# A change to a kernel

A Trainium2 kernel in raw Bass. Each change is traced through the code before it is run; then its result is given, and at the end why.

## The inputs

From the reference program:

~~~python
D_MODEL = 1024
BATCH = 1
SEQ = 256
DEPTH = 1
CHUNK = 64
N_MEM = 256
EPS = 1e-6
NEG_INF = -1e30
N_NORMS = 6
BRANCH_DIM = D_MODEL // 2
N_BRANCH = 3
HEAD_DIM = 64
A_Q_HEADS = BRANCH_DIM // HEAD_DIM
A_KV_HEADS = 2
A_GROUP = A_Q_HEADS // A_KV_HEADS
A_Q_DIM = A_Q_HEADS * HEAD_DIM
A_KV_DIM = A_KV_HEADS * HEAD_DIM
WINDOW = 128
WINDOW_CHUNKS = WINDOW // CHUNK
ATT_BLOCK = 128
SGU_CHUNK = 128
SGU_GROUPS = 4
SGU_DIM = BRANCH_DIM
SGU_GROUP_DIM = SGU_DIM // SGU_GROUPS
POOL_WINDOWS = (2, 4, 8, 16)
POOL_GROUPS = 4
POOL_DIM = BRANCH_DIM
POOL_GROUP_DIM = POOL_DIM // POOL_GROUPS
IN_SIZES = (A_Q_DIM, A_KV_DIM, A_KV_DIM, SGU_DIM, SGU_DIM, POOL_DIM, N_BRANCH * D_MODEL)
IN_DIM = A_Q_DIM + 2 * A_KV_DIM + 2 * SGU_DIM + POOL_DIM + N_BRANCH * D_MODEL
MEM_HEADS = 4
MEM_HEAD_DIM = 128
MEM_DIM = MEM_HEADS * MEM_HEAD_DIM
D_FF = 4 * D_MODEL
DEPTH_2 = 2
N_A = DEPTH_2 // 2
N_B = DEPTH_2 - N_A
N_HEADS = D_MODEL // HEAD_DIM
N_META = 16
BLOCK = 128
CONV_WIDTH = 3
def setup_inputs(seed=0):
    out = dict(first_inputs(seed))
    for name, value in second_inputs(seed + 1).items():
        if name != "x":
            out[name + "_2"] = value
    return out
def setup_inputs(seed=0):
    import zlib
    import numpy as np
    out = dict(_drawn_inputs(seed))
    spreads = {}
    factors = {'attn_sinks': 8.0,
     'norm_mix_g_2': 5.196,
     'norm_ffn_g_2': 4.959,
     'ffn_conv_b_2': 8.0,
     'rw_w1_2': 8.0,
     'rw_w2_2': 8.0,
     'rw_a0_2': 4.356,
     'rw_a1_2': 4.645,
     'rw_a2_2': 4.725,
     'rw_lnx_g_2': 64.0,
     'rw_lnx_b_2': 64.0,
     'kv_norm_g_2': 26.658,
     'final_norm_g_2': 8.082}
    for name, (base, spread) in spreads.items():
        noise = np.random.default_rng([zlib.crc32(name.encode()), seed]).standard_normal(out[name].shape)
        drawn = base * np.exp(spread * noise) if base else spread * noise
        out[name] = __import__('jax').numpy.asarray(drawn.astype(out[name].dtype))
    for name, factor in factors.items():
        out[name] = (out[name] * factor).astype(out[name].dtype)
    return out
~~~

## The kernel

This version passes the check below. Parts that the changes do not touch are left out, as marked.

~~~python
from contextlib import ExitStack
from dataclasses import dataclass
import numpy as np
import concourse.bass as bass
from concourse import mybir
ALU = mybir.AluOpType
ACT = mybir.ActivationFunctionType
F32 = mybir.dt.float32
AX_X = mybir.AxisListType.X
P = 128
D = 1024
KT = D // P
S = 256
META = 16
L = S + META
RING = 8
BLK = 8 * P
EPS = 1e-6
GN_EPS = 64e-5
# ... lines 20 to 46 left out
N_COLS = _n
# ... lines 48 to 84 left out
    at, n = {}, 0
    for k, v in parts.items():
        at[k] = (n, n + v.shape[1])
# ... lines 88 to 90 left out
N_CONSTS = CONST_AT["stick_mask"][0]
class Chain:
    def __init__(self, eng, sem):
        self.eng, self.sem, self.n, self.loop = eng, sem, 0, None
# ... lines 95 to 99 left out
        self.loop, self.per, self.base = index, per, self.n
# ... lines 101 to 105 left out
        self.sem, self.names, self.next = sem, names.split(), 0
# ... lines 107 to 110 left out
    def wait(self, eng, name, it=None):
        n = self.names.index(name) + 1
        eng.wait_ge(self.sem, n if it is None else it * len(self.names) + n)
class Steps:
    def __init__(self, sem, steps):
        self.sem, self.at, n = sem, {}, 0
        for step in steps.split():
            name, count = step.split(":")
            self.at[name], n = n, n + int(count)
    def wait(self, eng, name, n=1):
        eng.wait_ge(self.sem, self.at[name] + n)
# ... lines 122 to 155 left out
        self.t, self.width, self.at = tensor, width, 0
# ... lines 157 to 168 left out
def program(nc, stream, x_t, mem_t, meta_t, cols_d, consts_d, sinks_d, ws_t, b_sp, w_pool,
            w1_d, a1_d, g1_d, w2_d, a2_d, g2_d, out_t):
    with ExitStack() as ctx:
        def sem(name):
            return ctx.enter_context(nc.semaphore(name))
        ring = ctx.enter_context(nc.sbuf_tensor("ring", [P, RING, BLK], F32))
# ... lines 175 to 178 left out
        rs = ctx.enter_context(nc.sbuf_tensor("rs", [P, L], F32))
        width = (212863 // 4) - (RING * BLK + N_CONSTS + N_COLS + KT * L + 64 + L) - 16
        width -= width % 8
        arena = ctx.enter_context(nc.sbuf_tensor("arena", [P, width], F32))
        ps = ctx.enter_context(nc.psum_tensor("ps", [P, 8, 512], F32))
        def const(name, rows=P):
            a, b = CONST_AT[name]
            return consts[0:rows, a:b]
# ... lines 187 to 193 left out
        ident = const("ident")
        xr = res[:, :, META:L]
        one = Space(arena, width)
# ... lines 197 to 246 left out
        landed = [sem(f"landed{i}") for i in range(RING)]
# ... lines 248 to 259 left out
        arms_pe = Steps(sem("arms_pe"), "sgu_turned:1 pool_out:1 sgu_out:2 att_out:2")
        arms_dve = Steps(sem("arms_dve"), "sgu_normed:1 sgu_turned_copied:1 yb_done:1 ya_done:2")
# ... lines 262 to 265 left out
        tail_act = Steps(sem("tail_act"), "out:16 hm:12 mem_v:1 ym_sq0:2 ym_scaled0:1 ym_sq1a:1 hf0:8 ym_sq1:1 ym_scaled1:1 hf1:8 hf_sq:2")
        tail_dve = Steps(sem("tail_dve"), "out_added:1 res_out:4 hm_added:1 mem_turned:2 mem_done:1 "
                                          "ym_taken01:2 ym_added0:1 ym_taken2:1 res_ym0:2 ym_taken3:1 ym_added1:1 "
                                          "res_ym1:2 hf_added:1")
        tail_pe = Steps(sem("tail_pe"), "queries:4 ym_ready:2 hf_summed:1")
# ... lines 271 to 296 left out
        for name, y, sums in (("gate", Seven(FIRST["in"] + 18, P, [4], (0, 2), TIGHT, 0, GATES, 0, True), 1),
                              ("upq", Seven(FIRST["up"], P, [4], (3, 0), WIDE_UP, UH // 2, FF // 2, -UH, True), 1),
                              ("down", Seven(FIRST["down"], P, [4] * 4, (4, 0), SPLIT, 0, 4, 0, True), 4),
                              ("rw_k", Seven(FIRST["rw_k"], T2, [4], (0, 4), WIDE, 0, 4, GB, True), 1),
                              ("rw_o", Seven(FIRST["rw_o"], T2, [4], (0, 4), SPLIT, 1, 4, GB, True), 1),
                              ("ffa_up", Seven(FIRST["ffa_up"], T2, [4], (0, 4), CHAIN, 1, F2, GB, True, CHAINED), 2),
# ... lines 303 to 312 left out
        def product_at(y, i, p, more=1):
            bank, at = y.place[p]
# ... lines 315 to 319 left out
        def arrived(eng, b, it=None):
            v = 16 * (b // RING + 1)
            eng.wait_ge(landed[b % RING], v if it is None else it * 16 + v)
        two = Space(arena, width)
        ar = two.take(2, KT, L)
        bk = two.take(2, KT, L)
        kkn, r_y = ar[:, 0], ar[:, 1]
# ... lines 327 to 330 left out
        s16a, s16b = two.take(L), two.take(L)
# ... lines 332 to 334 left out
        two.at = 4 * KT * L
        twa, twa_back, tg1_first, tg0 = two.take(L), two.take(L), two.take(L), s16b
        two.at = lora_at
# ... lines 338 to 345 left out
        two.at = lora_at
        cum = two.take(KT, L)
        turned_bk = bk.rearrange("p s q t -> p (s q t)").rearrange("p (q m) -> p q m", q=KT)
        xo, y_sq = bk[:, 0], bk[:, 1]
# ... lines 350 to 361 left out
        two.at = lora_at + KT * (64 + 64 + 160) + 4 * D + 4 * KT * L
        en = two.take(KT, L)
        dec = two.take(KT, NC)
        two.at = chunk_at
# ... lines 366 to 372 left out
        two.at = lw_at
        tm = [two.take(KT * CH) for _ in range(2)]
        ysb = [two.take(KT * CH) for _ in range(2)]
        assert two.at <= lw_at + KT * L
        three = Space(arena, width)
# ... lines 378 to 384 left out
        at = KT * L * 3 + 4 * L + F2 * L
        XSUM["ffn"] = [arena[:, at + n * F2 // 2 * (L // 2):at + (n + 1) * F2 // 2 * (L // 2)].rearrange(
            "p (k t) -> p k t", k=F2 // 2) for n in range(3)]
        at += 3 * F2 // 2 * (L // 2)
        WSUM["ffn"] = [arena[:, at + 2048 * n:at + 2048 * (n + 1)].rearrange("p (n k m) -> p n k m", n=4, k=4)
                       for n in range(2)]
        assert at + 4096 <= KT * L * 7 + 4 * L + F2 * L
        act2_at = KT * L * 2 + 4 * L
        act2_4 = arena[:, act2_at:act2_at + F2 * L].rearrange("p (k b t) -> p k b t", k=F2 // 2, b=2)
        at = KT * L * 7 + 4 * L + F2 * L
        QUADS["ffn"] = [arena[:, at + 2 * L * n:at + 2 * L * (n + 1)].rearrange("p (n t) -> p n t", n=4)
# ... lines 396 to 401 left out
        at = three.at
        square_w = [arena[:, at + 2048 * n:at + 2048 * (n + 1)].rearrange("p (n k m) -> p n k m", n=4, k=4)
                    for n in range(2)]
        at += 4096
        square_x = [[arena[:, at + (4 * b + n) * 4 * T2:at + (4 * b + n + 1) * 4 * T2].rearrange("p (k t) -> p k t", k=4)
                     for n in range(4)] for b in range(2)]
        at += 32 * T2
        square_q = [arena[:, at + 4 * T2 * n:at + 4 * T2 * (n + 1)].rearrange("p (n t) -> p n t", n=4)
                    for n in range(2)]
        assert at + 8 * T2 <= width
        for n, (name, x) in enumerate((("rw_o", xo), ("sb_k", hf), ("sb_q", hq[:, :, K0:L]), ("sb_o", compact(oT)),
# ... lines 413 to 416 left out
        hf_scaled = {"ffa": arena[:, at:at + KT * L].rearrange("p (n t) -> p n t", n=KT),
                     "ffb": arena[:, at:at + KT * L2].rearrange("p (n t) -> p n t", n=KT)}
        SCALED = {name + "_up": x.rearrange("p (k b) t -> p k b t", b=2) for name, x in hf_scaled.items()}
        at += KT * L
        XSUM_SCALED = [arena[:, at + n * 4 * T2:at + (n + 1) * 4 * T2].rearrange("p (k t) -> p k t", k=4)
                       for n in range(4)]
        assert at + 16 * T2 <= width
        partial_kept = sem("partial_sums_kept")
        SRC["gate"] = SRC["upq"] = h.rearrange("p (k b) t -> p k b t", b=2)
        XSUM["upq"] = [arena[:, y1_at + 512 * n:y1_at + 512 * (n + 1)].rearrange("p (k t) -> p k t", k=4)
                      for n in range(4)]
        WSUM["upq"] = [arena[:, a:a + 2048].rearrange("p (n k m) -> p n k m", n=4, k=4)
# ... lines 429 to 431 left out
        WSUM["gate"] = [arena[:, a:a + 2048].rearrange("p (n k m) -> p n k m", n=4, k=4)
                        for a in (gates_at + 24 * S + 24 * P, keys_at)]
        QUADS["gate"] = [arena[:, a:a + 1024].rearrange("p (n t) -> p n t", n=8) for a in (lora_at, lora_at + 1024)]
        QUADS["upq"] = [arena[:, a:a + 1024].rearrange("p (n t) -> p n t", n=8) for a in (tmp_at, tmp_at + 1024)]
        assert keys_at + 2048 + S + 2048 <= tmp_at and tmp_at + 2048 <= width and y1_at + 2048 <= keys_at
# ... lines 437 to 439 left out
        WSUM["rw_k"] = [arena[:, a:a + 2048].rearrange("p (n k m) -> p n k m", n=4, k=4)
                        for a in (5 * KT * L, chunk_at)]
        QUADS["rw_k"] = [arena[:, a:a + 4 * T2].rearrange("p (n t) -> p n t", n=4)
# ... lines 443 to 449 left out
        four = Space(arena, width)
        four.at = KT * L
# ... lines 452 to 455 left out
        assert four.at <= KT * L * 2 + 4 * L + F2 * L
        ZC = [0, L2, L2 + L - P]
        stick_mask = const("from_head")[:, 0:ZW]
# ... lines 459 to 466 left out
        ld_l = sem("ld_lora")
        mixed, mix_part, gated = sem("mixed"), sem("mixed_slices"), sem("gated")
        lora_mm, head_mm = sem("lora_mm"), sem("head_mm")
        pe2 = Marks(sem("time_mix_pe"), "wa heads_turned g1_parts g1 kk_sum")
        act2m = Marks(sem("time_mix_act"), "tw heads_kept g1_parts_kept tg tg1 tg1_moved kk_squared kk_root")
# ... lines 472 to 478 stand in the diff
        PART_A, PART_B = slice(0, TA), slice(TA, L)
# ... lines 480 to 493 stand in the diff
            t0 = 0 if c == 0 else META + CH * (c - 1)
            return t0, META if c == 0 else CH
        def levels_of(c):
            return LEVELS[:3] if c == 0 else LEVELS
        gram_ready, gram_masked = sem("gram_ready"), sem("gram_masked")
# ... lines 499 to 502 left out
        def past(c, more):
            return sum(len(levels_of(d)) + more for d in range(c % 2, c, 2))
        def head_rows_of(x, half, of_head):
            return x[HALF[half], of_head:KT:2]
# ... lines 507 to 526 left out
        def second_tensor(pe, mm, tiles, total):
            def squares_at(i):
# ... lines 529 to 532 left out
                for k in (2 * i, 2 * i + 1):
                    last = mm(gps(6), const("mean"), xm[0][:, k, :], k == 0, k == KT - 1)
# ... lines 535 to 544 left out
            for i in range(1, 4):
                last = squares_at(i)
            last.then_inc(summed, 1)
            for i in range(1, 4):
                last = lora_now_and_back(i)
# ... lines 550 to 556 stand in the diff
                for n in range(4):
                    b = FIRST["rw_r"] + n
                    if i == 0:
                        arrived(pe, b)
                    for k in (2 * i, 2 * i + 1):
                        last = mm(gps(n), ring[:, b % RING, k * P:(k + 1) * P], xm[0][:, k, :], k == 0, k == KT - 1)
# ... lines 563 to 572 left out
            for n in range(2):
                last = mm(ps[0:32, 7, 0:L], const("ident64")[:, 32 * n:32 * n + 32], tg1_first, n == 0, n == 1)
# ... lines 575 to 581 left out
            def lora_out(j, bank, freed, w, src, w_b=None, src_b=None):
                n = j % 8
                pe.wait_ge(*freed)
                last = mm(gps(bank), w[:, n * P:(n + 1) * P], src, True, w_b is None)
                if w_b is not None:
                    last = mm(gps(bank), w_b[:, n * P:(n + 1) * P], src_b, False, True)
                last.then_inc(lora_mm, 1)
            for n in range(4, KT):
# ... lines 590 to 592 left out
                for j in (2 * n - 8, 2 * n - 7):
                    pe.wait_ge(ev["lora"], 2 * j + 2)
                    for at, w in ((0, w2s), (1, a2s)):
                        r = slice(64 * at, 64 * at + 64)
# ... lines 597 to 603 left out
            def value_block(n, at, freed):
# ... lines 605 to 608 left out
                lora_out(16 + n, beside(at) if n < 5 else at, freed, g2s, tg0[:, :], g2t, tg1)
# ... lines 610 to 612 left out
            for n in range(KT):
                last = mm(ps[head_rows(n, 32), beside(1), 0:L], to_heads(n), xx[:, n, :], n < 4, n >= 4)
# ... lines 615 to 618 left out
            def spread_kk(n, slot, freed):
                pe.wait_ge(*freed)
                mm(gps(beside(slot)), const("from_head")[head_rows(n), n * P:(n + 1) * P], s16a[head_rows(n), :]
# ... lines 622 to 629 left out
            for n in range(KT):
                if n < 3:
                    pe.wait_ge(ev["exp_kk"], 6 + n)
                elif n == 3:
                    pe.wait_ge(ev["lora"], GB + 21)
                else:
# ... lines 636 to 661 stand in the diff
                pe.wait_ge(sq_added, i + 1)
                at = slice(K0 if i >= 2 else 0, L)
                mm(gps(bank, L - at.start), const("mean"), sqb[:, 0, at], True, False)
                pe.wait_ge(res_sq, 8 * i + 8)
                mm(gps(bank, L - at.start), const("mean"), sqb[:, 7, at], False, True).then_inc(summed, 1)
            def ffn(name, i, before):
# ... lines 668 to 670 left out
                for m in range(F2):
                    if m in CHAINED:
# ... lines 673 to 675 left out
                        continue
                    for s in (2 * m, 2 * m + 1):
# ... lines 678 to 683 left out
                        for k in range(KT):
# ... lines 685 to 687 left out
                            last = mm(gps(3 + 4 * (s % 2), L - at.start), ring[:, b % RING, k * P:(k + 1) * P],
# ... lines 689 to 715 left out
        def seven_products(pe, mm, name, second=None, only=None, within=None):
# ... lines 717 to 725 left out
            for i in y.pairs() if only is None else (only,):
# ... lines 727 to 730 left out
                for g, n in enumerate(y.groups):
# ... lines 732 to 756 left out
                    for p in () if y.chained else order_of:
                        if p in (6, 7, 3):
                            pe.wait_ge(w_summed, done + {6: 2, 7: 3, 3: 4}[p])
                        bank = y.place[p][0]
                        for l in range(n):
                            last = mm(product_at(y, i, p), w_of[p][:, l, :], x_of[p][:, 4 * g + l, :],
                                      g == 0 and l == 0 and p == lead[bank],
                                      g == len(y.groups) - 1 and l == n - 1 and p == end[bank])
# ... lines 765 to 801 left out
        def x_sums(link, tt, name, at=slice(None), scaled=False, count=True):
# ... lines 803 to 810 left out
        def seven_vector(dve, tt, name, quads, then=None, ready=1):
# ... lines 812 to 821 left out
        def chunk_tensor(pe, mm, value):
# ... lines 823 to 849 left out
            def flip(c):
# ... lines 851 to 853 left out
                for n, (q, p) in enumerate(heads):
                    r = HALF[q % 2]
                    last = mm(ps[r, 2 * (c % 2), at(q, p)], tmt[c][r, at(q, p)], const("ident64")[r, :],
# ... lines 857 to 878 left out
            def turn(c):
# ... lines 880 to 884 left out
                if c < NC - 1:
                    for q in range(KT):
                        out = ps[:, 6 + q // 4, (q % 4) * P:(q % 4 + 1) * P]
                        if c:
                            last = nc.tensor.transpose(out, bk_pair(q, c), ident)
                        else:
                            for slot in range(2):
                                last = mm(out[HALF[slot], :], bk_first(q, slot), ident)
# ... lines 893 to 895 left out
                for q in range(KT):
                    last = mm(ps[HALF[1 - q % 2], 5, q // 2 * P:(q // 2 + 1) * P], vv[:, q, toks(c)], ident)
                last.then_inc(turned, 1)
            def rhs_at(q):
                return slice(q // 2 * CH, (q // 2 + 1) * CH)
# ... lines 901 to 939 left out
                    out = ps[HALF[p], 5, q * CH:q * CH + w]
                    u_and_v, weights = uv[c % 2][:, q, p, :], gram[c][:, q, p, CH:CH + w]
                    last = add_on(out, u_and_v, weights) if c else mm(out, u_and_v, weights)
                last.then_inc(o_ready, 1)
            def centre_a(i):
# ... lines 945 to 953 stand in the diff
            pe.wait_ge(ev["lora"], GB + 21)
            grams(0)
            value(6)
            pe.wait_ge(ev["lora"], GB + 22)
            flip(0)
# ... lines 959 to 1037 left out
            turn(4)
            pe.wait_ge(t_turned[0], past(4, 0) + len(levels_of(4)))
            centre_a(2)
            centre_a(3)
            keys(4)
# ... lines 1043 to 1065 stand in the diff
        def value_tile(pe, mm, j, k0=0, k1=KT):
            b = value_block(j)
            if k0 == 0:
                arrived(pe, b)
                if j >= 2:
                    pe.wait_ge(ev["sb_v"], j - 1)
            for k in range(k0, k1):
                last = mm(ps[:, 3 - j % 2, 0:L], ring[:, b % RING, k * P:(k + 1) * P], hf[:, k, :], k == 0, k == KT - 1)
            if k1 == KT:
                last.then_inc(used, 1)
        def z_products(pe, mm, u):
            if u >= 1:
                pe.wait_ge(k_zr, u)
            for i in range(3):
                for p in range(2):
                    r = slice(64 * p, 64 * p + 64)
# ... lines 1082 to 1084 left out
        def turn_values(pe, u):
# ... lines 1086 to 1088 left out
            for n in range(3):
                last = nc.tensor.transpose(ps[:, 7, n * P:(n + 1) * P], vT[:, u, KEYS[n]:KEYS[n] + P], ident)
            last.then_inc(k_vt, 1)
        def stick_tensor(pe, mm, t):
# ... lines 1093 to 1096 left out
            if 0 <= u < KT:
# ... lines 1098 to 1100 left out
                for e in range(2):
                    mm(ps[:, 4 + e, 0:ZW], const("after"), ll[b][:, e, :], True, False)
                    mm(ps[:, 4 + e, LATER:ZC[1]], const("ones"), ll[b][:, e, ZC[1]:ZC[2]], False, False)
                    tails = ps[:, 4 + e, LATER:ZC[2]].rearrange("p (a b) -> p a b", a=2)[:, :, P:L - P]
                    last = mm(tails, const("ones"), over(ll[b][:, e, ZC[2]:ZW], 2), False, True)
# ... lines 1106 to 1110 left out
            if 0 <= u < KT:
# ... lines 1112 to 1122 left out
                for i in range(3):
                    for p in range(2):
                        r = slice(64 * p, 64 * p + 64)
# ... lines 1126 to 1128 left out
        def load_lora(act):
            for dst, src in ((wa_now[:, :, 0:64], w1_d), (wa_now[:, :, 64:P], a1_d), (g1s, g1_d), (w2s[0:64, :], w2_d), (a2s[64:P, :], a2_d),
                             (g2s, g2_d[0:P, :]), (g2t[0:32, :], g2_d[P:160, :])):
                act.dma_start(dst, src).then_inc(ld_l, 16)
        def second_scalar(act, link, f, root):
            cp = nc.scalar.copy
# ... lines 1135 to 1138 left out
                for k in (2 * i, 2 * i + 1):
                    last = f(hnp[:, k, 1:L + 1], res[:, k, :], ACT.Copy, scale=col("mix_g", k))
                last.then_inc(hn_raw, 1)
            root(6, L, which=9)
            dve2.wait(act, "wa_summed")
# ... lines 1144 to 1150 stand in the diff
            pe2.wait(act, "g1")
            act2m.reach(f(tg0, ps[:, 6, 0:L], ACT.Sigmoid), "tg")
            act2m.reach(f(tg1_first[0:32, :], ps[0:32, 7, 0:L], ACT.Sigmoid), "tg1")
            def lora_kept(j, bank):
                act.wait_ge(lora_mm, j + 1)
                if j < 16:
                    n = j // 2
                    ins = f((bb if j % 2 else lw)[:, n, :], gps(bank), ACT.Sigmoid, bias=col("a0" if j % 2 else "w0", n))
                else:
                    ins = cp(gg[:, j - 16, :], gps(bank))
                ins.then_inc(ev["lora"], 1)
            def value_kept(n):
                act.wait_ge(used, FIRST["rw_v"] + n + 1)
                cp(vv[:, n, :], gps(n % GB)).then_inc(ev["rw_v"], 1)
# ... lines 1165 to 1174 left out
            act2m.reach(cp(tg1[0:32, :], tg1_first[0:32, :]), "tg1_moved")
# ... lines 1176 to 1182 left out
            act2m.reach(f(s16a, s16a, ACT.Sqrt), "kk_root")
# ... lines 1184 to 1186 left out
            for n in range(KT):
                act.wait_ge(head_mm, KT + n + 1)
                cp(hnp[:, n, 0:L], gps(4 + (14 + n) % GB)).then_inc(ev["exp_rk"], 1)
# ... lines 1190 to 1241 left out
        def chunk_scalar(act, last_value):
            f, cp = nc.scalar.activation, nc.scalar.copy
            def turn(c):
                if c < NC - 1:
# ... lines 1246 to 1248 left out
                    for n in range(2):
                        src = ps[:, 6 + n, :].rearrange("p (q a j) -> p q a j", q=KT // 2, a=2)
                        dst = low[c % 2][:, 4 * n:4 * n + 4, :, :]
                        if c:
                            ins = cp(dst, src)
                        else:
                            ins = f(dst, src, ACT.Copy, scale=const("meta_rows")[:, 0:1])
# ... lines 1256 to 1259 left out
                for half in range(2):
                    cp(head_rows_of(uv[c % 2], half, 1 - half),
                       ps[HALF[half], 5, :].rearrange("p (i a j) -> p i a j", i=KT // 2, a=2)).then_inc(v_copied, 1)
            def keep(c, m=1):
                li = LEVELS.index(m) + 1 if m > 1 else 0
                act.wait_ge(u_ready[c % 2], past(c, 1) + li + 1)
                cp(tm[c % 2], ps[:, 2 * (c % 2), :]).then_inc(t_kept[c % 2], 1)
            def rhs(c):
# ... lines 1268 to 1270 left out
                cp(rhs_, ps[:, 6:8, 0:KT // 2 * CH]).then_inc(rhs_done, 1)
            def upper(c):
                act.wait_ge(uu_ready, c + 1)
                cp(head_rows_of(uv[c % 2], 1, 1), ps[HALF[1], 4, :].rearrange("p (i a j) -> p i a j", i=KT // 2, a=2)
                   ).then_inc(u_upper, 1)
            def answer(c):
                t0, w = span_of(c)
                act.wait_ge(o_ready, c + 1)
                cp(ar[:, 1, :, t0:t0 + w], ps[:, 5, :].rearrange("p (q j) -> p q j", q=KT)[:, :, 0:w]
                   ).then_inc(o_copied, 1)
            def squared_a(i):
                y_pe.wait(act, "centred_a", i + 1)
                f(y_sq[:, 2 * i:2 * i + 2, PART_A], ps[:, BANK_A[i], 0:2 * TA].rearrange("p (n t) -> p n t", n=2),
# ... lines 1284 to 1290 stand in the diff
            keep(1)
            for m in LEVELS[:2]:
                keep(0, m)
                keep(1, m)
            keep(1, 8)
# ... lines 1296 to 1334 left out
            root("a", PART_A)
            answer(4)
            y_pe.wait(act, "centred_b")
            f(y_sq[:, :, PART_B], ps[:, 0, :].rearrange("p (n t) -> p n t", n=KT), ACT.Square).then_inc(y_act.sem, 1)
            root("b", PART_B)
# ... lines 1340 to 1353 left out
        def second_vector(dve, link, v, tt, stt, ts, inverse_root, take):
# ... lines 1355 to 1358 left out
            for i in range(4):
                c = slice(2 * i, 2 * i + 2)
                dve.wait_ge(hn_raw, i + 1)
                link(tt(hn[:, c, :], hn[:, c, :], over(rs[:, 0:L], 2), ALU.mult))
# ... lines 1363 to 1368 left out
            link(tt(twa, gps(4), rs[:, 0:L], ALU.mult))
            link(tt(twa_back, gps(5), rs[:, 0:L], ALU.mult))
# ... lines 1371 to 1406 left out
            def scaled_keys(n0, n1):
                dve.wait_ge(ev["rw_k"], GB + n1)
                for n in range(n0, n1):
                    ts(kkn[:, n, :], k2[:, n, :], col("k_k", n), None, ALU.mult)
            dve.wait_ge(ev["lora"], GB + 15)
            link(ts(lw, lw, -float(np.exp(-0.5)), None, ALU.mult))
            for q in range(KT):
                ins = v.tensor_tensor_scan(cum[:, q, :], const("scan"), lw[:, q, :], 0.0, ALU.mult, ALU.add)
# ... lines 1415 to 1423 left out
            link(tt(same_head, ident, const("centre"), ALU.subtract))
            ts(same_head, same_head, 64.0, None, ALU.mult)
# ... lines 1426 to 1437 left out
            dve2.reach(ts(s16a, ps[:, 5, 0:L], 1e-24, None, ALU.max), "kk_floor")
            act2m.wait(dve, "kk_root")
            dve2.reach(v.reciprocal(s16a, s16a), "kk_inv")
            for n in range(KT):
                dve.wait_ge(head_mm, n + 1)
                tt(kkn[:, n, :], kkn[:, n, :], gps(4 + (n if n < 4 else n + 1) % GB), ALU.mult).then_inc(ev["exp_kk"], 1)
            dve.wait_ge(ev["exp_kk"], 8)
            dve2.reach(tt(bb_mixed, kkn, bb, ALU.mult), "kkn")
            dve2.wait(dve, "kkn")
# ... lines 1447 to 1452 left out
            stt(out=kkn, in0=kkn, scalar=-1.0, in1=epre, op0=ALU.mult, op1=ALU.mult)
# ... lines 1454 to 1456 left out
            def bonus(n):
                dve.wait_ge(ev["exp_rk"], n + 1)
                dve.wait_ge(ev["rw_v"], GB + n + 1)
                dve.wait_ge(ev["lora"], GB + 16 + n + 1)
                link(tt(rkv[:, n, :], vv[:, n, :], hnp[:, n, 0:L], ALU.mult))
                stt(out=rkv[:, n, :], in0=rkv[:, n, :], scalar=col("lnx_b", n), in1=gg[:, n, :], op0=ALU.add,
                    op1=ALU.mult)
            def gate(name, src, part, ns):
# ... lines 1465 to 1474 stand in the diff
            def gate_a(i):
# ... lines 1476 to 1483 stand in the diff
            gate("b", ps[:, 0, :].rearrange("p (n t) -> p n t", n=KT), PART_B, slice(0, KT))
            outputs_a(1)
            variance("b", 4, PART_B, TB)
            inverse("b", PART_B)
            outputs_a(2)
# ... lines 1489 to 1496 stand in the diff
                    at = tokens(name)
                    tt(res[:, j, at], res[:, j, at], gps(j % GB, L - at.start), ALU.add).then_inc(ev[name], 1)
            def quads_to_res(name, i, which, queries=False):
                y = SEVEN[name]
                q = QUADS[name][i % 2]
# ... lines 1502 to 1530 left out
                if queries:
                    dve.wait_ge(ev[name], 2 * i + 2)
                    for j in (2 * i, 2 * i + 1):
                        last = ts(hq[:, j, :], res[:, j, :], col("mix_g", 8 + j), None, ALU.mult)
                    if i == 3:
                        last.then_inc(hq_scaled, 1)
            def quads_scaled(name, i, dst):
# ... lines 1538 to 1549 left out
                at = tokens(name) if name == "sb_q" else slice(0, 2 * y.t)
                tt(dst, dst, over(rs[:, at], 2), ALU.mult).then_inc(ev[name], 2)
            def quads_chained(name, i, dst):
# ... lines 1553 to 1557 left out
                bank = y.banks[y.turn(i)]
                tt(quarters[:, 2:4, :], q[:, 0:2, 0:y.t], ps[:, bank:bank + 2, 0:y.t], ALU.add)
# ... lines 1560 to 1562 left out
                if i < SCALED_FROM:
                    link(last)
                    last = tt(dst, dst, over(rs[:, 0:2 * y.t], 2), ALU.mult)
                last.then_inc(ev[name], 2)
            dve.wait_ge(gated, 6)
# ... lines 1568 to 1581 left out
            for j in range(2):
                dve.wait_ge(used, FIRST["sb_k"] + j + 1)
                tt(kT[:, j, :], gps(4 + j), rs[:, 0:L], ALU.mult).then_inc(ev["sb_k"], 1)
            def keys_and_sums(i):
                quads_scaled("sb_k", i, kT[:, 2 * i:2 * i + 2, :])
                if i < 3:
                    dve.wait_ge(hq_scaled, 1)
                    x_sums(link, tt, "sb_q", slice(2 * i - 2, 2 * i))
# ... lines 1590 to 1592 left out
            for t in range(KT + 2):
                stick_vector(dve, t, tt, stt, ts, cpv)
# ... lines 1595 to 1607 left out
            for i in range(4):
                part = hf[:, 2 * i:2 * i + 2, META:L]
                tt(part, part, over(rs[:, META - K0:L2], 2), ALU.mult).then_inc(final, 1)
        def ffn_vector(dve, link, tt, stt, name, layer, quads_chained):
            b = FIRST[name + "_up"]
            width = L - tokens(name).start
# ... lines 1614 to 1617 left out
            for m in range(F2):
                if m in CHAINED:
                    quads_chained(up, m, uu[:, (2 * m) % 4:(2 * m) % 4 + 2, :])
                else:
                    for s in (2 * m, 2 * m + 1):
                        dve.wait_ge(used, b + s + 1)
                        tt(uu[:, s % 4, :], gps(3 + 4 * (s % 2), width), rs[:, 0:width], ALU.mult).then_inc(ev[up], 1)
# ... lines 1625 to 1652 left out
        def chunk_vector(dve, link, v, tt, cpv, gate_a, variance, inverse, bonus):
            def blocks(bank):
                return ps[:, bank, :].rearrange("p (q j) -> p q j", q=KT)
            ident = over(const("ident64"), KT)
            def blocks_of_row(x):
                return x.rearrange("p (q j) -> p q j", q=KT)
            def grams(c):
                for hq in range(2):
                    dve.wait_ge(gram_ready, 2 * c + hq + 1)
                    for p in range(2):
                        tt(gram[c][:, 4 * hq:4 * hq + 4, p, :],
                           ps[:, 4 + 2 * hq + p, :].rearrange("p (q j) -> p q j", q=4),
                           over(const("causal" if c else "causal0"), 4), ALU.mult).then_inc(gram_masked, 1)
            def first(c):
# ... lines 1667 to 1673 left out
                tt(blocks_of_row(tmt[c]), blocks_of_row(tmt[c]), ident, ALU.add).then_inc(first_inverse, 1)
# ... lines 1675 to 1774 left out
        def stick_vector(dve, t, tt, stt, ts, cpv):
            b, c, e = t % 2, (t - 1) % 2, ee[t % 3]
            if t < KT:
# ... lines 1778 to 1784 left out
                ts(ll[b], zs[b], 0.0, None, ALU.max).then_inc(k_l1, 1)
# ... lines 1786 to 1788 left out
            if t < KT:
                dve.wait_ge(used, value_block(t) + 1)
                tt(vT[:, t, :], ps[:, 3 - t % 2, 0:L], rs[:, 0:L], ALU.mult).then_inc(ev["sb_v"], 1)
# ... lines 1792 to 1804 left out
        def _(sp):
            gains = COLS["g_norm"] + 8
            sp.dma_start(cols[:, 0:gains], cols_d[:, 0:gains]).then_inc(ld_gains, 16)
            sp.dma_start(ring[:, 0, :], stream[0]).then_inc(landed[0], 16)
            sp.dma_start(merged[:, 6:8, :], x_t[:, 6:8, :]).then_inc(ld_x[3], 16)
            sp.dma_start(cols[:, gains:], cols_d[:, gains:]).then_inc(ld_cols, 16)
            for b in range(1, RING):
                sp.dma_start(ring[:, b, :], stream[b]).then_inc(landed[b], 16)
            def in_order(b0, b1):
                turns = (b1 - b0) // RING
                with sp.Fori(0, turns) as i:
                    for b in range(b0, b0 + RING):
                        sp.wait_ge(used, i * RING + (b - RING + 1))
                        sp.dma_start(ring[:, b % RING, :], stream[bass.ds(i * RING + b, 1)].rearrange(
                            "o p c -> p (o c)")).then_inc(landed[b % RING], 16)
                for b in range(b0 + turns * RING, b1):
                    sp.wait_ge(used, b - RING + 1)
                    sp.dma_start(ring[:, b % RING, :], stream[b]).then_inc(landed[b % RING], 16)
            def in_pairs(name):
                y = SEVEN[name]
                per = len(y.groups)
                for i in range(4):
                    for g in range(per):
                        for r in range(2):
                            b = y.block(i, g) + r
                            sp.wait_ge(used, b - RING + 1)
                            sp.dma_start(ring[:, b % RING, :], stream[y.first + per * (2 * i + r) + g]
                                         ).then_inc(landed[b % RING], 16)
            def queries_ahead_of_values():
                order = [FIRST[name] + j for name in ("sb_q", "sb_v") for j in range(KT)]
                for b, src in enumerate(order, FIRST["sb_v"]):
                    sp.wait_ge(used, b - RING + 1)
                    sp.dma_start(ring[:, b % RING, :], stream[src]).then_inc(landed[b % RING], 16)
# ... lines 1838 to 1849 left out
        def _(pe):
            def mm(out, lhs, rhs, start=True, stop=True):
                return nc.tensor.matmul(out, lhs, rhs, start=start, stop=stop)
            def tiles(name, b0, n, rhs, t, j0=0, norm=None, bank0=0, after=None):
                e = ev[name]
                def body(s, it=None):
                    b, j = b0 + s, j0 + s
                    arrived(pe, b, it)
                    pe.wait_ge(e, j + 1 if it is None else it * RING + (j + 1))
# ... lines 1859 to 1876 left out
            def slice_done(part, whole, which, k):
                if k in (0, 2, 4):
                    pe.wait_ge(part, 3 * which[0] + k // 2 + 1)
# ... lines 1880 to 1903 left out
            mm(ps[:, 2, 0:S], const("mean"), y1[:, 0, :]).then_inc(summed, 1)
# ... lines 1905 to 1972 left out
            for at, u in enumerate(ARMS):
# ... lines 1974 to 1978 left out
                src = (ya, yb, yc)[u % 3]
# ... lines 1980 to 1999 left out
            mm(ps[:, 0, 0:S], const("mean"), sq[:, 7, :], False, True).then_inc(summed, 1)
# ... lines 2001 to 2003 left out
            for j in range(4):
# ... lines 2005 to 2011 left out
                if j == 1:
# ... lines 2013 to 2015 left out
                    mm(ps[:, 4, 0:S], const("mean"), sq[:, 1, :], False, True).then_inc(summed, 1)
# ... lines 2017 to 2096 left out
            def total_hf():
# ... lines 2098 to 2100 left out
                mm(ps[:, 7, 0:S], const("mean"), sq[:, 1, :], False, True).then_inc(tail_pe.sem, 1)
# ... lines 2102 to 2124 left out
        def _(act):
            link = Chain(act, act_chain)
            f = nc.scalar.activation
            def root(bank, t, scale=1.0, which=0):
                act.wait_ge(summed, which)
                f(rs[:, 0:t], ps[:, bank, 0:t], ACT.Sqrt, bias=eps_c, scale=scale).then_inc(rooted, 1)
# ... lines 2131 to 2142 left out
            for dst, src in ((sink_sb, sinks_d), (wst, ws_t), (wpl, w_pool), (bsp, b_sp.to_broadcast([P, 512])),
                             (res[:, :, 0:META], meta_t)):
                act.dma_start(dst, src).then_inc(ld_s, 16)
            b = FIRST["in"]
            for j in range(4, 18):
# ... lines 2148 to 2151 left out
                src = ps[:, j % GB, 0:S]
                if j < 6:
                    f(qkv[:, j, :], src, ACT.Copy).then_inc(ev["qkvs"], 1)
                elif j < 14:
                    f((su if j < 10 else sv)[:, (j - 6) % 4, :], src, ACT.Gelu_apprx_tanh).then_inc(ev["qkvs"], 1)
                else:
                    f(pcp[:, j - 14, META:L], src, ACT.Copy).then_inc(ev["qkvs"], 1)
# ... lines 2159 to 2211 left out
            def square(dst, src):
                f(dst, src, ACT.Square).then_inc(tail_act.sem, 1)
# ... lines 2214 to 2252 left out
            def root_ym(hh):
                act.wait_ge(summed, 6 + hh)
                f(rs[:, HALVES[hh]], ps[:, 6 + hh, 0:P], ACT.Sqrt, bias=eps_c).then_inc(rooted, 1)
# ... lines 2256 to 2291 left out
        def _(dve):
            link = Chain(dve, dve_chain)
            v = nc.vector
            tt, stt, ts = v.tensor_tensor, v.scalar_tensor_tensor, v.tensor_scalar
# ... lines 2296 to 2317 left out
            for i in range(4):
                c = slice(2 * i, 2 * i + 2)
                tt(h[:, c, :], hu[:, c, :], over(rs[:, 0:S], 2), ALU.mult).then_inc(norm_part if i < 3 else normed, 1)
            for j in range(4):
                dve.wait_ge(used, FIRST["in"] + j + 1)
                tt(qkv[:, j, :], ps[:, 4 + j, 0:S], rs[:, 0:S], ALU.mult).then_inc(ev["qfirst"], 1)
# ... lines 2324 to 2350 left out
            tt(memn, memn, over(rs[:, 0:S], KT), ALU.mult).then_inc(normed0, 1)
# ... lines 2352 to 2354 left out
            for r in range(2):
# ... lines 2356 to 2368 left out
                ts(m, m, -1.0, None, ALU.mult).then_inc(at_m, 1)
# ... lines 2370 to 2390 left out
            tt(sv, sv, over(rs[:, 0:S], 4), ALU.mult).then_inc(arms_dve.sem, 1)
# ... lines 2392 to 2396 left out
            for c in range(2):
                part = yb[:, :, c * P:(c + 1) * P]
# ... lines 2399 to 2407 left out
            for at, u in enumerate(ARMS):
# ... lines 2409 to 2413 left out
                src, g = ps[:, at % GB, 0:S], gates[:, 8 * br + n, :]
                if br == 2:
                    tt(merged[:, n, :], g, src, ALU.mult).then_inc(ev["branch"], 1)
                else:
                    tt(tmp[:, br, :], g, src, ALU.mult).then_inc(ev["branch"], 1)
# ... lines 2419 to 2449 left out
            for j in range(4):
                tail_pe.wait(dve, "queries", j + 1)
                tt(qm[:, j, :], ps[:, j, 0:S], rs[:, 0:S], ALU.mult).then_inc(ev["mem_q"], 1)
            for c in range(2):
# ... lines 2454 to 2458 left out
                ts(m, m, -(128 ** -0.5), None, ALU.mult).then_inc(mm_m, 1)
            for c in range(2):
# ... lines 2461 to 2463 left out
                part = msc[:, 4 * c:4 * c + 4, :]
                tt(part, part, tot.unsqueeze(2).to_broadcast([P, 4, 2 * P]), ALU.mult).then_inc(mm_n, 1)
# ... lines 2466 to 2556 left out
        def _(pool):
# ... lines 2558 to 2574 left out
            for k in range(4):
                src = (win_a, win_b)[k % 2]
# ... lines 2577 to 2585 left out
            pool2.reach(g.tensor_tensor(heads_by_gain, const("to_head").rearrange("p (n h) -> p n h", n=KT),
                                        col_wide("lnx_g", 0, KT, 16), ALU.mult), "heads_scaled")
# ... lines 2588 to 2593 left out
            for n in range(2):
                half = slice(64 * n, 64 * n + 64)
# ... lines 2596 to 2634 left out
    both = lambda w: w.reshape(*w.shape[:-1], 2, F2, P).swapaxes(-3, -2).reshape(w.shape)
# ... lines 2636 to 2673 left out
~~~

## The check

Each version is built for the chip and then run in the instruction-level simulator with its race detector on. The run must end, and the outputs must be finite and agree with the reference within bounds. A version can fail by a data race, a semaphore race, a deadlock, NaN or inf, wrong values, a read of memory that it has not written, or a refusal by the build. The simulator fills memory that was never written with NaN and refuses most reads of bytes that still belong to an earlier tile.

## Change 1, to the kernel above

~~~diff
--- before.py
+++ after.py
@@ -472,7 +472,7 @@
         dve2 = Marks(sem("time_mix_dve"), "wa_summed rk kk_floor kk_inv kkn")
         pool2 = Marks(sem("time_mix_pool"), "heads_scaled wa_scaled g2_filled")
         y1_sq, hn_raw = sem("y1_squared"), sem("hn_raw")
-        y_pe = Steps(sem("y_pe"), "centred_a:4 sum_a:1 spread_a0:1 centred_b:1 spread_a1:1 sum_b:1 spread_a2:1 spread_a3:1 spread_b:1")
+        y_pe = Steps(sem("y_pe"), "centred_a:4 sum_a:1 spread_a:2 centred_b:1 sum_b:1 spread_b:1")
         y_act = Steps(sem("y_act"), "squared_a:4 root_a:1 squared_b:1 root_b:1")
         y_dve = Steps(sem("y_dve"), "gated_a:4 var_a:1 inv_a:1 gated_b:1 var_b:1 inv_b:1")
         TA, TB = META + CH * (NC - 2), CH
@@ -480,14 +480,15 @@
         BANK_A, SPREAD_A = (2, 3, 0, 1), (2, 3, 7, 6)
         rkv, same_head = en, w2s[:, 0:P]
         head_at = lora_at + KT * (64 + 64 + 160) + 4 * D + 5 * KT * L + KT * NC
-        assert head_at + 6 * P <= width
+        assert head_at + 2 * P <= width
         def head_rows(n, rows=16):
             return slice(32 * (n % 4), 32 * (n % 4) + rows)
         def to_heads(n):
             a = CONST_AT["to_head"][0] + n * 16
             return consts[:, a:a + 32]
         def scaled_heads(n):
-            return (arena[:, head_at + n * P:head_at + (n + 1) * P] if n < 6 else rs[:, (n - 6) * P:(n - 5) * P])[0:16, :]
+            at = head_at + n // 4 * P
+            return arena[head_rows(n), at:at + P]
         heads_by_gain = arena[:, tmp_at + KT * P:tmp_at + KT * P + KT * 16].rearrange("p (n h) -> p n h", n=KT)
         HALF = [slice(0, CH), slice(CH, P)]
         def span_of(c):
@@ -550,7 +551,7 @@
             pe2.reach(last, "wa")
             pe.wait_ge(rooted, 9)
             for n in range(KT):
-                last = nc.tensor.transpose(ps[0:16, 6 + n // 4, (n % 4) * P:(n % 4 + 1) * P], heads_by_gain[:, n, :], ident)
+                last = mm(ps[head_rows(n), 6 + n // 4, 0:P], heads_by_gain[:, n, :], ident)
             pe2.reach(last, "heads_turned")
             for i in range(4):
                 pe.wait_ge(mix_part, i + 1)
@@ -636,26 +637,27 @@
                     pe.wait_ge(ev["exp_rk"], n - 3)
                 mm(gps(beside(14 + n)), same_head, hnp[:, n, 0:L]).then_inc(head_mm, 1)
             chunk_tensor(pe, mm, lambda n: value_block(n, n - 5, (ev["rw_v"], GB + n)))
-            def first_outputs(j, part, freed, g0, slices):
+            def first_outputs(j, part, freed, g0, groups):
                 b = FIRST["rw_o"] + j
                 if g0 == 0:
                     arrived(pe, b)
-                for k in range(KT):
+                for g in range(groups):
                     if j == 0:
-                        pe.wait_ge(gated, g0 + k // slices + 1)
-                    last = mm(ps[:, j, part], ring[:, b % RING, k * P:(k + 1) * P], xo[:, k, part],
-                              k == 0, k == KT - 1)
+                        pe.wait_ge(gated, g0 + g + 1)
+                    for k in range(g, KT, groups):
+                        last = mm(ps[:, j, part], ring[:, b % RING, k * P:(k + 1) * P], xo[:, k, part],
+                                  k == 0, k == KT - 1)
                 if freed:
                     last.then_inc(used, 1)
             y_dve.wait(pe, "gated_b")
-            first_outputs(0, PART_A, False, 0, 2)
+            first_outputs(0, PART_A, False, 0, 4)
             y_dve.wait(pe, "inv_b")
             for n in range(KT):
-                last = mm(ps[:, 5, n * TB:(n + 1) * TB], scaled_heads(n), s16a[0:16, PART_B])
+                last = mm(ps[:, 4 + n % 2, n // 2 * TB:(n // 2 + 1) * TB], scaled_heads(n), s16a[head_rows(n), PART_B])
             last.then_inc(y_pe.sem, 1)
-            first_outputs(1, PART_A, False, 0, 2)
+            first_outputs(1, PART_A, False, 0, 4)
             for j in range(2):
-                first_outputs(j, PART_B, True, 4, 4)
+                first_outputs(j, PART_B, True, 4, 2)
             pe.sem_inc(ev["rw_o"], GB)
             seven_products(pe, mm, "rw_o")
             def total_of(i, bank):
@@ -945,9 +947,10 @@
                 if i == 0:
                     pe.wait_ge(o_copied, NC - 1)
                 mm(ps[:, BANK_A[i], 0:2 * TA], const("centre"), r_y[:, 2 * i:2 * i + 2, PART_A]).then_inc(y_pe.sem, 1)
-            def spread_a(i):
-                for n in (2 * i, 2 * i + 1):
-                    last = mm(ps[:, SPREAD_A[i], (n % 2) * TA:(n % 2 + 1) * TA], scaled_heads(n), s16a[0:16, PART_A])
+            def spread_a(half):
+                for n in range(4 * half, 4 * half + 4):
+                    last = mm(ps[:, SPREAD_A[n % 4], half * TA:(half + 1) * TA], scaled_heads(n),
+                              s16a[head_rows(n), PART_A])
                 last.then_inc(y_pe.sem, 1)
             value(5)
             pe.wait_ge(ev["exp_rk"], 8)
@@ -1043,23 +1046,19 @@
             recall(4)
             y_act.wait(pe, "squared_a", 4)
             for n in range(KT):
-                last = mm(ps[0:16, 7, 0:TA], const("to_head")[:, n * 16:(n + 1) * 16], y_sq[:, n, PART_A],
-                          n == 0, n == KT - 1)
+                last = mm(ps[head_rows(n, 32), 7, 0:TA], to_heads(n), y_sq[:, n, PART_A], n < 4, n >= 4)
             last.then_inc(y_pe.sem, 1)
             solve(4)
             answer(4)
             y_dve.wait(pe, "inv_a")
             spread_a(0)
+            spread_a(1)
             pe.wait_ge(o_copied, NC)
             mm(ps[:, 0, :], const("centre"), r_y[:, :, PART_B]).then_inc(y_pe.sem, 1)
-            spread_a(1)
             y_act.wait(pe, "squared_b")
             for n in range(KT):
-                last = mm(ps[0:16, 4, 0:TB], const("to_head")[:, n * 16:(n + 1) * 16], y_sq[:, n, PART_B],
-                          n == 0, n == KT - 1)
+                last = mm(ps[head_rows(n, 32), 4, 0:TB], to_heads(n), y_sq[:, n, PART_B], n < 4, n >= 4)
             last.then_inc(y_pe.sem, 1)
-            spread_a(2)
-            spread_a(3)
         def keep_busy(pe, mm, n):
             for _ in range(n):
                 mm(ps[:, 6, L:512], const("ones"), consts[:, 0:512 - L])
@@ -1144,7 +1143,7 @@
             act2m.reach(f(twa[0:64, :], twa[0:64, :], ACT.Tanh), "tw")
             pe2.wait(act, "heads_turned")
             for n in range(KT):
-                last = cp(scaled_heads(n), ps[0:16, 6 + n // 4, (n % 4) * P:(n % 4 + 1) * P])
+                last = cp(scaled_heads(n), ps[head_rows(n), 6 + n // 4, 0:P])
             act2m.reach(last, "heads_kept")
             pe2.wait(act, "g1_parts")
             act2m.reach(cp(tg1_first, gps(7)), "g1_parts_kept")
@@ -1284,7 +1283,7 @@
                   ACT.Square).then_inc(y_act.sem, 1)
             def root(name, part):
                 y_dve.wait(act, "var_" + name)
-                f(s16a[0:16, part], s16a[0:16, part], ACT.Sqrt).then_inc(y_act.sem, 1)
+                f(s16a[:, part], s16a[:, part], ACT.Sqrt).then_inc(y_act.sem, 1)
             f(small[0:16, 60:61], small[0:16, 0:1], ACT.Sqrt)
             keep(0)
             last_value()
@@ -1465,10 +1464,10 @@
                 tt(kkn[:, ns, part], src, gg[:, ns, part], ALU.mult).then_inc(y_dve.sem, 1)
             def variance(name, bank, part, t):
                 y_pe.wait(dve, "sum_" + name)
-                ts(s16a[0:16, part], ps[0:16, bank, 0:t], 1.0 / 64, GN_EPS, ALU.mult, ALU.add).then_inc(y_dve.sem, 1)
+                ts(s16a[:, part], ps[:, bank, 0:t], 1.0 / 64, GN_EPS, ALU.mult, ALU.add).then_inc(y_dve.sem, 1)
             def inverse(name, part):
                 y_act.wait(dve, "root_" + name)
-                v.reciprocal(s16a[0:16, part], s16a[0:16, part]).then_inc(y_dve.sem, 1)
+                v.reciprocal(s16a[:, part], s16a[:, part]).then_inc(y_dve.sem, 1)
             def outputs(src, part, ns):
                 link(tt(kkn[:, ns, part], kkn[:, ns, part], src, ALU.mult))
                 tt(xo[:, ns, part], kkn[:, ns, part], rkv[:, ns, part], ALU.add).then_inc(gated, 1)
@@ -1476,8 +1475,8 @@
                 y_act.wait(dve, "squared_a", i + 1)
                 gate("a", ps[:, BANK_A[i], 0:2 * TA].rearrange("p (n t) -> p n t", n=2), PART_A, slice(2 * i, 2 * i + 2))
             def outputs_a(i):
-                y_pe.wait(dve, f"spread_a{i}")
-                outputs(ps[:, SPREAD_A[i], 0:2 * TA].rearrange("p (n t) -> p n t", n=2), PART_A, slice(2 * i, 2 * i + 2))
+                y_pe.wait(dve, "spread_a", 2)
+                outputs(ps[:, SPREAD_A[i], 0:2 * TA].rearrange("p (n t) -> p n t", n=2), PART_A, slice(i, KT, 4))
             chunk_vector(dve, link, v, tt, cpv, gate_a, variance, inverse, bonus)
             outputs_a(0)
             y_act.wait(dve, "squared_b")
@@ -1489,8 +1488,7 @@
             outputs_a(3)
             y_pe.wait(dve, "spread_b")
             for i in range(2):
-                outputs(ps[:, 5, 4 * TB * i:4 * TB * (i + 1)].rearrange("p (n t) -> p n t", n=4), PART_B,
-                        slice(4 * i, 4 * i + 4))
+                outputs(ps[:, 4 + i, 0:4 * TB].rearrange("p (n t) -> p n t", n=4), PART_B, slice(i, KT, 2))
             def add_to_res(name, i):
                 for j in range(2):
                     dve.wait_ge(used, FIRST[name] + j + 1)
~~~

### Trace

1. The hunks, in order.
 - `y_pe` is re-counted: `spread_a:2` sits before `centred_b`, replacing four single steps spread around it.
 - The assert becomes `head_at + 2 * P`. `scaled_heads(n)` moves to arena rows `32*(n%4)..+16`, column block `n // 4`, and `rs` is no longer used.
 - The head transposes become `mm` into banks 6 and 7, rows `head_rows(n)`, columns 0:128.
 - `first_outputs` walks k in strides of `groups`. spread_b goes to banks 4 and 5.
 - `spread_a(half)` writes banks 2, 3, 7, 6. sum_a (bank 7) and sum_b (bank 4) write four quadrants with `to_heads(n)`, and the PE order changes.
 - ACT copies heads from `head_rows(n)`, and its roots cover `s16a[:, part]`.
 - DVE variance and inverse cover all partitions. The `outputs` slices are strided.

2. Semaphore counts on `y_pe`. Bases are centred_a 0, sum_a 4, spread_a 5, centred_b 7, sum_b 8, spread_b 9. The PE issues four `centre_a` (1..4), sum_a (5), `spread_a(0)` (6), `spread_a(1)` (7), centred_b (8), sum_b (9), and spread_b (10) in `second_tensor`. `y_pe.wait(dve, "spread_a", 2)` waits for 7. ACT's centred_b wait is 8, variance b waits 9, and the last outputs wait 10. Every wait matches its producer. One engine makes all the increments, and the Trainium skill's TensorE page says matmuls complete in program order.

3. Is there a cycle? After `inv_a` the PE issues both spreads, then waits `o_copied` NC. ACT gives that in `answer(4)`, issued after `root("a")`. Root a needs var_a, which needs sum_a, already issued. DVE's `outputs_a(0)` needs 7, then squared_b. squared_b needs centred_b, which needs only `o_copied`. sum_b needs squared_b. `first_outputs(0)` needs gated_b and gated 1..4. DVE reaches `outputs_a(3)` after inverse b, whose inputs come from sum_b, already issued. spread_b waits inv_b. No cycle.

4. Heads by matmul. `mm(ps[head_rows(n), 6 + n // 4, 0:P], heads_by_gain[:, n, :], ident)` has K=128, M=16, N=128, and gives the transpose. n=0..3 occupy bank 6 at rows 0, 32, 64, 96, and n=4..7 do the same in bank 7. Does start=True of n=1 harm n=0? The cleared bits belong to another quadrant, and nothing accumulates. Bank 6 was read by root 9, and `pe.wait_ge(rooted, 9)` precedes. ACT copies partition for partition into the new slots after `heads_turned`.

5. Storage. n=5 goes to rows 32..47, columns `head_at+128..+256`, and n=1 to the same rows in the first block. All eight slots are disjoint and 256 columns suffice. The old use ran to 768 columns there, so no full-height tile could live in them. The space need falls.

6. sum_a. `to_heads(n)` is 32 columns wide, so rows 32(n%4)..+31 are all written. n=0..3 start and n=4..7 accumulate in the same quadrants. In quadrant 0, rows 0:16 hold the head sums of tiles 0 and 4, the other heads being zero. The zero rows become GN_EPS and then a finite reciprocal. `scaled_heads(4)` selects only its own heads. Values agree with the old 16-row form.

7. Rows 16:32 of each quadrant are now evaluated too. For n<7 these columns are the next `to_head` block, so the sums are non-negative. For n=7 they are 16 columns of whatever constant follows `to_head`. Could that be negative and give Sqrt a NaN? The kk path uses the same 32 columns but floors with `1e-24, None, ALU.max`; this path only adds GN_EPS. It could also be `from_head`, over which `stick_mask` is laid later, making a new read against that load. The constant order and the load of the mask are left out. The risk stays open and no printed line turns it into a failure. The spread matmuls read only 16 rows, so such rows would not reach an output.

8. Operands of the spreads. lhsT is `arena[head_rows(n), at:at+P]` and rhs is `s16a[head_rows(n), part]`. Both start at 32(n%4), K=16, M=128, which is legal. Writers: ACT for the heads, DVE variance, ACT root and DVE reciprocal for `s16a`, all over 128 partitions. Old `s16a` readers (`spread_kk`) are PE matmuls before sum_a, and variance waits on sum_a, so the overwrite is ordered.

9. Row tiles and banks. The Trainium skill's PSUM page warns that different row tiles must not write one bank at once. In `spread_a`, n%4 picks both row tile and bank: n=0,4 use row 0 and bank 2; n=1,5 row 32 and bank 3; n=2,6 row 64 and bank 7; n=3,7 row 96 and bank 6. Each bank sees one row tile. In spread_b, n=0 (row 0) and n=2 (row 64) both use bank 4; n=1 and n=3 share bank 5. One matmul in the other bank stands between them. On silicon this overlap is doubtful, since concurrent row tiles start about 4 ns apart. Whether the check models it is not shown. This is a second open risk, of kind B.

10. Banks freed for the spreads. Banks 2 and 3 were read by `gate_a(0)` and `gate_a(1)`; the `inv_a` wait lies past all gated_a. Bank 7 was read by variance a, also before inv_a. Bank 6 was last an rhs source; `solve(4)` and `answer(4)` precede, and that copy must precede the solve. The exact wait is left out. Columns: half 1 ends at 2*TA = 416, within 512. spread_b's bank 4 was read by variance b, which inv_b covers. Bank 5 was read by ACT's answer, and `o_copied` NC covers it.

11. sum_b over four quadrants of bank 4. Earlier uu data there is read by ACT `upper` and by DVE. `answer(4)` consumed both, and `o_copied` NC precedes sum_b.

12. Output mapping. Bank `SPREAD_A[i]` holds n=i at 0:TA and n=i+4 at TA:2TA, matching `slice(i, KT, 4)`. Bank 4+i holds n=i,i+2,i+4,i+6 at n//2, matching `slice(i, KT, 2)`. `first_outputs` with 4 groups runs k=0,4,1,5,2,6,3,7, waiting gated 1,2,3,4. With 2 groups it runs 0,2,4,6,1,3,5,7, waiting 5 and 6. k=0 is first and k=7 last, so start and stop stay right. gated totals 6, which the later wait expects.

13. DVE read of its own writes: `outputs_a(0)` now reads `kkn` tile 4, written by `gate_a(2)`. Waiting for 7 passes through the PE's inv_a wait, which counts past all four gates. `rkv` tile 4 comes from `bonus(4)`, whose place in the chunk loop is left out; the old code needed tile 7 only at `outputs_a(3)`. Bonuses as filler before the final inverse would be covered the same way.

14. Weighing. Counts, slots, tile order and lifetimes all close. The riskiest new access is spread_a into all four banks at once, closed by `y_dve.wait(pe, "inv_a")`. Left open are the 16 extra columns of `to_heads(7)`, the row tiles sharing banks 4 and 5, and the unseen place of the bonuses. None is shown to fail. The forecast is a pass, with a race as the main alternative.

Verdict before the run: it passes the check (chance of passing: 72 in 100).

### Result

The version failed with a data race.

~~~text
PsumBankConflict: PSUM bank conflict (core 0): PE WRITE(ps) and the earlier PE WRITE(ps) both use PSUM bank 4, partitions 0-31, and nothing orders them: the earlier instruction is PE instruction #3704 and engine PE is only synchronized with PE instructions through #3695. PSUM collision: two Tensor Engine matmuls from different row tiles (stationary operands at SBUF partitions 0 and 64, tiling mode 32x128) write the same PSUM bank quadrant (partitions 0-127 and 0-127) without ordering. The PE array runs different row tiles of one tiling mode concurrently; on trn2 this is NRT error 1004 (PSUM_COLLISION) at 4 or more fp32 columns per matmul and silently wrong sums at 1-2 columns.
Prior Instruction I-5025 :  PE Matmult wait:S[y_dve]>=9 out=[dt.float32@ps_set+2048:[[4096, 128], [1, 64]]] in=[dt.float32@arena_set+15440:[[38696, 16], [1, 64]], dt.float32@arena_set+37608:[[38696, 16], [1, 128]]] start_tensor_calc=True stop_tensor_calc=True tile_size=(32, 128) tile_position=(0, 0) 
Current Instruction I-5027 :  PE Matmult out=[dt.float32@ps_set+2112:[[4096, 128], [1, 64]]] in=[dt.float32@arena_set+2491984:[[38696, 16], [1, 64]], dt.float32@arena_set+2514152:[[38696, 16], [1, 128]]] start_tensor_calc=True stop_tensor_calc=True tile_size=(32, 128) tile_position=(64, 0) 
~~~

## Trying a fix

Step 9 found this fault: spread_b. Earlier I-5025 uses partition 0, and current I-5027 partition 64, both in bank 4. Bank 5 repeats it with rows 32 and 96. Each row tile needs its own bank; `SPREAD_A[n % 4]` supplies four, already drained by `gated` 4.

~~~diff
--- before.py
+++ after.py
@@ -654,5 +654,5 @@
             y_dve.wait(pe, "inv_b")
             for n in range(KT):
-                last = mm(ps[:, 4 + n % 2, n // 2 * TB:(n // 2 + 1) * TB], scaled_heads(n), s16a[head_rows(n), PART_B])
+                last = mm(ps[:, SPREAD_A[n % 4], n // 4 * TB:(n // 4 + 1) * TB], scaled_heads(n), s16a[head_rows(n), PART_B])
             last.then_inc(y_pe.sem, 1)
             first_outputs(1, PART_A, False, 0, 4)
@@ -1489,5 +1489,9 @@
             y_pe.wait(dve, "spread_b")
             for i in range(2):
-                outputs(ps[:, 4 + i, 0:4 * TB].rearrange("p (n t) -> p n t", n=4), PART_B, slice(i, KT, 2))
+                for q in (i, i + 2):
+                    link(tt(kkn[:, q:KT:4, PART_B], kkn[:, q:KT:4, PART_B],
+                            ps[:, SPREAD_A[q], 0:2 * TB].rearrange("p (n t) -> p n t", n=2), ALU.mult))
+                ns = slice(i, KT, 2)
+                tt(xo[:, ns, PART_B], kkn[:, ns, PART_B], rkv[:, ns, PART_B], ALU.add).then_inc(gated, 1)
             def add_to_res(name, i):
                 for j in range(2):
~~~

Each bank now keeps the row tile it had in `spread_a`. `first_outputs(0, PART_A, False, 0, 4)` waits for `gated` 4 before spread_b, so all four banks have been read. Two linked multiplies precede each addition, so `gated` still ends at 6 and the groups still match. The new risks are a left-out write to bank 6 or 7 and the unseen body of `link`. Later matmuls in `rw_o` could also show a hidden fault. A pass is likely. Chance of passing: 88 in 100.

The patched version passed the check.

The run confirms that spread_b passes once each row tile has its own bank; it was not run on a chip. The patch cures the fault: the conflicting pair no longer shares a bank, and no wait was added for the PE. It gives up the change's two-bank layout and two of its wide multiplies, which become four linked ones. The move of n=1 and n=3 was not tested alone.

## Why change 1 failed

The deciding rule is in the Trainium skill's PSUM page and in the message: different row tiles may not write one bank at the same time, and software must order them. Disjoint columns do not help. Before the change every spread_b matmul read `s16a[0:16, PART_B]`, a single row tile, so one shared bank was safe.

A chip would be harmed: the same page reports error 1004 measured at four or more fp32 columns, and here there are 64.

The trace in hindsight. Step 9 reached the fault and let it go: it cited the rule, then wrote "One matmul in the other bank stands between them" and "Whether the check models it is not shown". A matmul between them in another bank orders nothing. The pipelined starts about 4 ns apart, which the step itself names, leave the two writes free to overlap, and the check counts a PSUM bank conflict as a data race. The same step showed `spread_a` giving each row tile its own bank.

Step 14 then ranked a pair that no wait separates beside mere unknowns and wrote of them "None is shown to fail". It also named `spread_a` as the riskiest new access, although step 9 had shown each of its banks to serve one row tile. The access to rank first was spread_b. The other open points, the extra columns of `to_heads(7)` and the place of the bonuses, are untouched by the repair, and the patched version passed the check.

To carry over. When a change moves small-K matmul operands onto different 32-partition start rows, tabulate row tile against PSUM bank for each n. Two row tiles of one tiling mode that write the same bank and quadrant with no completion wait between them can collide, even at disjoint columns or with another matmul issued between.
